# A change to a kernel

A Trainium2 kernel in raw Bass. Each change is traced through the code before it is run; then its result is given, and at the end why.

## The inputs

From the reference program:

~~~python
D_MODEL = 1024
BATCH = 1
SEQ = 512
DEPTH = 1
F32 = jnp.float32
EPS = 1e-6
NEG_INF = -1e30
N_BRANCH = 4
BRANCH_W = D_MODEL // 2
HEAD_DIM = 64
Q_BLOCK = 128
DA_HEADS = BRANCH_W // (2 * HEAD_DIM)
CONV_W = 3
POOL_WINDOWS = (2, 4, 8, 16)
N_POOL = len(POOL_WINDOWS)
POOL_GROUP = BRANCH_W // N_POOL
SW_WINDOW = 128
SW_Q_HEADS = BRANCH_W // HEAD_DIM
SW_KV_HEADS = 2
SW_REP = SW_Q_HEADS // SW_KV_HEADS
PEER_HEADS = 8
PEER_NKEYS = 128
PEER_EXPERTS = PEER_NKEYS * PEER_NKEYS
PEER_DKEY = 256
PEER_TOPK = 16
PEER_CHUNK = 128
COL_SIZES = (
    DA_HEADS * 2 * HEAD_DIM, DA_HEADS * 2 * HEAD_DIM, DA_HEADS * 2 * HEAD_DIM,
    BRANCH_W, BRANCH_W, BRANCH_W,
    BRANCH_W,
    SW_Q_HEADS * HEAD_DIM, SW_KV_HEADS * HEAD_DIM, SW_KV_HEADS * HEAD_DIM,
    N_BRANCH * D_MODEL,
)
IN_COLS = sum(COL_SIZES)
SPLIT_POINTS = tuple(int(v) for v in np.cumsum(COL_SIZES)[:-1])
kernel_name = 'hybrid_gated_parallel_mixers_peer'
_drawn_inputs = setup_inputs
def setup_inputs(seed: int = 0) -> dict:
    key = jax.random.key(seed)
    ks = jax.random.split(key, 24)
    L, D = DEPTH, D_MODEL
    def nrm(k, shape, scale):
        return jax.random.normal(k, shape, F32) * scale
    return {
        'x': nrm(ks[0], (BATCH, SEQ, D), 1.0),
        'c': nrm(ks[1], (BATCH, D), 1.0),
        'w_ada': nrm(ks[2], (L, D, 6 * D), 0.5 * D ** -0.5),
        'b_ada': nrm(ks[3], (L, 6 * D), 0.01),
        'g_norm1': 1.0 + nrm(ks[4], (L, D), 0.02),
        'w_in': nrm(ks[5], (L, D, IN_COLS), D ** -0.5),
        'lam_q1': nrm(ks[6], (L, HEAD_DIM), 0.1),
        'lam_k1': nrm(ks[7], (L, HEAD_DIM), 0.1),
        'lam_q2': nrm(ks[8], (L, HEAD_DIM), 0.1),
        'lam_k2': nrm(ks[9], (L, HEAD_DIM), 0.1),
        'g_subln': 1.0 + nrm(ks[10], (L, 2 * HEAD_DIM), 0.02),
        'conv_w': nrm(ks[11], (L, CONV_W, BRANCH_W), CONV_W ** -0.5),
        'w_pool': nrm(ks[12], (L, N_POOL, POOL_GROUP, POOL_GROUP), POOL_GROUP ** -0.5),
        'pool_scale': 1.0 + nrm(ks[13], (L, BRANCH_W), 0.1),
        'sinks': nrm(ks[14], (L, SW_Q_HEADS), 1.0),
        'w_branch': nrm(ks[15], (L, N_BRANCH, BRANCH_W, D), BRANCH_W ** -0.5),
        'w_o': nrm(ks[16], (L, D, D), D ** -0.5),
        'g_norm2': 1.0 + nrm(ks[17], (L, D), 0.02),
        'w_q': nrm(ks[18], (L, D, PEER_HEADS * PEER_DKEY), D ** -0.5),
        'sub_keys': nrm(ks[19], (L, 2, PEER_NKEYS, PEER_DKEY // 2), (PEER_DKEY // 2) ** -0.5),
        'u_experts': nrm(ks[20], (L, PEER_EXPERTS, D), D ** -0.5),
        'v_experts': nrm(ks[21], (L, PEER_EXPERTS, D), 1.0),
        'g_final': 1.0 + nrm(ks[22], (D,), 0.02),
    }
def setup_inputs(seed=0):
    import zlib
    import numpy as np
    out = dict(_drawn_inputs(seed))
    spreads = {}
    factors = {'g_norm1': 3.394,
     'lam_q1': 64.0,
     'lam_k1': 18.167,
     'lam_q2': 3.318,
     'lam_k2': 200.0,
     'g_subln': 45.376,
     'sinks': 57.88,
     'g_final': 22.689,
     'pool_scale': 7.864,
     'g_norm2': 8.0,
     'w_q': 2.998,
     'sub_keys': 2.97,
     'u_experts': 3.328,
     'v_experts': 2.986}
    for name, (base, spread) in spreads.items():
        noise = np.random.default_rng([zlib.crc32(name.encode()), seed]).standard_normal(out[name].shape)
        drawn = base * np.exp(spread * noise) if base else spread * noise
        out[name] = __import__('jax').numpy.asarray(drawn.astype(out[name].dtype))
    for name, factor in factors.items():
        out[name] = (out[name] * factor).astype(out[name].dtype)
    return out
~~~

## The kernel

This version passes the check below. Parts that the changes do not touch are left out, as marked.

~~~python
from contextlib import ExitStack
import concourse.bass as bass
from concourse import mybir
P = 128
F32 = mybir.dt.float32
F32R = mybir.dt.float32r
BF16 = mybir.dt.bfloat16
U32 = mybir.dt.uint32
ALU = mybir.AluOpType
ACT = mybir.ActivationFunctionType
AX = mybir.AxisListType
EPS = 1e-6
# ... lines 13 to 19 left out
D = 1024
S = 512
TT = S // P
KD = D // P
BW = 256
HALF = D // 2
CB = HALF // P
NBR = 4
HD = 64
HA = 4
IN_COLS = 8448
MIX_BLOCKS = 17
GATE_BLOCKS = 16
ADA_BLOCKS = 6 * D // BW
PH = 8
NK = 128
TOPK = 16
NE = NK * NK
PLAIN = 80
GATED = NE // P - PLAIN
FRONT = 0
AHEAD = GATED + FRONT
# ... lines 42 to 48 left out
        self.sem = sem
# ... lines 50 to 54 left out
KB = 1024
KEEP_AT = 16512
LOW = KEEP_AT + 2 * KB
H_AT, Y_AT, XT_AT, X2_AT, MERGED_AT = LOW, LOW + 32 * KB, LOW + 96 * KB, LOW + 112 * KB, LOW + 128 * KB
class Kit:
    def __init__(self, nc, stack, tag, at):
        self.nc, self.stack, self.tag, self.at = nc, stack, tag, at
    def sb(self, name, shape, dt=F32):
        size = 2 if dt == BF16 else 4
        for n in shape[1:]:
            size *= n
        t = self.nc.alloc_sbuf_tensor_at(f"{self.tag}_{name}", shape, dt, offset=self.at)
        self.at += -(-size // 32) * 32
        return t
    def ps(self, name, shape, dt=F32):
        return self.stack.enter_context(self.nc.psum_tensor(f"{self.tag}_{name}", shape, dt))
    def sem(self, name):
        return self.stack.enter_context(self.nc.semaphore(f"{self.tag}_{name}"))
    def count(self, name):
        return Count(self.sem(name))
# ... lines 75 to 102 left out
def modulate(nc, out, coef, x, bank, ready, engine):
    scale, shift = coef
# ... lines 105 to 112 left out
def phase_condition(nc, a, keep, raw, w_in, space, w_hi_ok, w_lo_ok):
    with ExitStack() as stack:
        k = Kit(nc, stack, "cond", Y_AT)
        ring = [k.sb(f"ada{j}", [P, KD, S]) for j in range(4)]
        rows = k.sb("rows", [P, P])
# ... lines 118 to 157 left out
        def _(sp):
# ... lines 159 to 162 left out
            for j in range(4):
                for half in range(2):
                    ks = slice(4 * half, 4 * half + 4)
# ... lines 166 to 292 left out
def phase_project(nc, a, keep, xt, space, raw, w_in, hi_ok, lo_ok, turned, spent):
    with ExitStack() as stack:
        k = Kit(nc, stack, "proj", XT_AT + 100 * KB)
        parts = weight_parts(space)
# ... lines 297 to 300 left out
        ring = [ka.sb(f"ada{j}", [P, KD, S]) for j in range(2)]
# ... lines 302 to 305 left out
        mm, out_ok = k.sem("mm"), k.sem("out_ok")
# ... lines 307 to 309 left out
        u_in, u_out = [k.sem(f"u_in{j}") for j in range(2)], [k.sem(f"u_out{j}") for j in range(2)]
# ... lines 311 to 346 left out
        def _(act):
            def store(b, j):
                if b == LAST_TURN + 1:
                    act.wait_ge(u_turned, IN_PROJECT)
                    for x in range(2):
                        act.wait_ge(u_out[x], 16 * (IN_PROJECT // 2))
                for m in range(2):
                    act.wait_ge(mm, 2 * b + m + 1)
                    nc.scalar.activation(xt[:, 2 * b + m, :], acc[2 * (j % 2) + m][:, :], ACT.Copy).then_inc(out_ok, 1)
# ... lines 356 to 440 left out
def phase_mix(nc, a, keep, xt, y_hi, y_lo, tanhs, turned, b_first, first_in):
    units = [u for i in range(TT) for u in [("A", i, h) for h in range(HA)] + [("B", i, g) for g in range(2)]]
    NU = len(units)
    with ExitStack() as stack:
# ... lines 445 to 463 left out
        raw = [kg.sb(f"raw{j}", [P, KD, P]) for j in range(2)]
        kg.at = Y_AT + 16 * KB
# ... lines 466 to 469 left out
        kg.at = Y_AT + 48 * KB
# ... lines 471 to 474 left out
        wg = a["w_in"][0].rearrange("(k p) n -> p k n", p=P)[:, :, MIX_BLOCKS * BW:]
        NG = NBR * KD
        names = ("g_in0 g_in1 g_hi g_lo g_mm th_ok th_out0 th_out1 masks small_in vt vn_ok sc stats exped normed tr pt_ok pv o_ok pool_d pw y2_ok conv_ok "
                 "ssq_ok root_ok on_ok yt y0_ok pads subg_ok u_in0 u_in1 u_turned u_out0 u_out1").split()
        sem = {n: k.sem(n) for n in names}
        dve_c, pool_c = k.count("dve_chain"), k.count("pool_chain")
        block = stack.enter_context(nc.Block())
        scale = HD ** -0.5
        def width(u):
            kind, i, _ = u
            return (i + 1) * P if kind == "A" else (P if i == 0 else 2 * P)
        def group(n):
            kind = units[n][0]
# ... lines 488 to 729 left out
        def _(pe):
# ... lines 731 to 740 left out
            def scores(n):
                kind, i, h = units[n]
# ... lines 743 to 748 left out
                for m in range(group(n)):
                    if kind == "A":
                        rows = slice(m * HD, (m + 1) * HD)
                        q, kk = xt[rows, M_AQ + h, qs], xt[rows, M_AK + h, 0:(i + 1) * P]
                    else:
                        rows = slice(m // 2 * HD, (m // 2 + 1) * HD)
# ... lines 755 to 813 left out
def phase_gate(nc, a, keep, xt, y_hi, y_lo, tanhs, m_hi, m_lo, gate1, gate2_row, w_o, wo_in, x2, x_in, b_first, first_in):
    with ExitStack() as stack:
# ... lines 816 to 818 left out
        raw = [k.sb(f"raw{j}", [P, CB, BW]) for j in range(2)]
# ... lines 820 to 823 left out
        gate2 = diag[:, :, :].rearrange("p k n -> p (k n)")
# ... lines 825 to 827 left out
        sem = {n: k.sem(n) for n in names}
# ... lines 829 to 838 left out
                    sp.wait_ge(sem["lo_ok"], s - 1)
# ... lines 840 to 858 left out
        def _(act):
            def split(r, d, wait=True):
                s, j = 4 * r + d, d % 2
                first = isinstance(r, int) and s < 2
                if first:
                    act.wait_ge(first_in[j], 16)
                else:
                    act.wait_ge(sem[f"b_in{j}"], (2 * r + d // 2) * 16)
                if wait:
                    act.wait_ge(sem["mm"], 2 * s - 2)
                nc.scalar.activation(hi[j][:, :, :], (b_first if first else raw)[j][:, :, :], ACT.Copy).then_inc(sem["hi_ok"], 1)
# ... lines 870 to 895 left out
                act.wait_ge(sem["add_ok"], 2 * (4 * (NBR - 2) + d) + 2)
                nc.scalar.activation(m_hi[:, 2 * d:2 * d + 2, :], merged[:, 2 * d:2 * d + 2, :], ACT.Copy, scale=0.5).then_inc(sem["m_hi_ok"], 1)
        @block.vector
        def _(dve):
            def split(r, d):
                dve.wait_ge(sem["hi_ok"], 4 * r + d + 1)
                from_mix = isinstance(r, int) and 4 * r + d < 2
                nc.vector.tensor_tensor(lo[d % 2][:, :, :], (b_first if from_mix else raw)[d % 2][:, :, :], hi[d % 2][:, :, :].bitcast(F32), ALU.subtract).then_inc(sem["lo_ok"], 1)
# ... lines 904 to 911 left out
                    dve.wait_ge(sem["mm"], 2 * s + m + 1)
                    if not first and not (isinstance(r, int) and r == 1 and d == 0):
                        dve.wait_ge(sem["add_ok"], 2 * (s - 4) + m - 1)
# ... lines 915 to 924 left out
                        dve.wait_ge(sem["lo_ok"], 2)
# ... lines 926 to 941 left out
        def _(pool):
            def add(r, d):
# ... lines 944 to 946 left out
                    nc.gpsimd.tensor_tensor(merged[:, c, :], merged[:, c, :], part[m][:, :], ALU.add).then_inc(sem["add_ok"], 1)
# ... lines 948 to 954 left out
                pe.wait_ge(sem["lo_ok"], s + 1)
# ... lines 956 to 962 left out
                    ins.then_inc(sem["mm"], 1)
# ... lines 964 to 977 left out
def phase_out(nc, keep, m_hi, m_lo, gate1, raw, w_in, x2, x_in, ahead):
    with ExitStack() as stack:
# ... lines 980 to 992 left out
        sem = {n: k.sem(n) for n in names}
# ... lines 994 to 1017 left out
        def _(dve):
            for n, (cs, bs) in enumerate(pieces):
                dve.wait_ge(sem["hi_ok"], n + 1)
                nc.vector.tensor_tensor(lo[:, cs, bs], raw[:, cs, bs], hi[:, cs, bs].bitcast(F32), ALU.subtract).then_inc(sem["lo_ok"], 1)
# ... lines 1022 to 1026 left out
            def add(i):
# ... lines 1028 to 1030 left out
                    dve.wait_ge(sem["mm"], n + 1)
# ... lines 1032 to 1055 left out
        def _(pe):
# ... lines 1057 to 1064 left out
            for i in range(TT):
                ts = slice(i * P, (i + 1) * P)
                for b in range(NB):
# ... lines 1068 to 1070 left out
                    for c in range(KD):
                        if i == 0 and (b, c) == (0, 0):
                            pe.wait_ge(sem["lo_ok"], 1)
                        elif i == 0 and c == (0 if b else KD // 2):
                            pe.wait_ge(sem["lo_ok"], b + 2)
                        ins = three(nc, acc[b][:, 0:BW], (m_hi[:, c, ts], m_lo[:, c, ts]), (hi[:, c, bs], lo[:, c, bs]), c == 0, c == KD - 1)
                    ins.then_inc(sem["mm"], 1)
# ... lines 1078 to 1080 left out
def load_queries(sp, a, raw, w_in, b):
    w = a["w_q"][0].rearrange("(q m r) n -> q r m n", q=4, m=KD)
    for x in range(4):
        sp.dma_start(raw[32 * x:32 * x + 32, :, :], w[x, :, :, bass.ds(b * BW, BW)]).then_inc(w_in, 16)
def load_experts(sp, a, raw, u_in, n):
    u = a["u_experts"][0].rearrange("(b m r) (q c) -> b q r m c", m=8, r=32, q=4)
    for q in range(4):
        sp.dma_start(raw[32 * q:32 * q + 32, :, :], u[bass.ds(n, 1), q].rearrange("o r m c -> (o r) m c")).then_inc(u_in, 16)
# ... lines 1089 to 1095 stand in the diff
def largest(nc, src, vals, index, step, fence):
    n = range(len(src))
    for x in n:
        step(nc.vector.max(vals[x][:, 0:8], src[x]), 0.28)
    fence()
# ... lines 1101 to 1112 left out
def phase_query(nc, a, keep, scores, top, topi, ranked, raw, w_in, ahead, spent):
    with ExitStack() as stack:
# ... lines 1115 to 1124 left out
        sem = {n: k.sem(n) for n in names}
# ... lines 1126 to 1128 left out
        def _(sp):
            sp.dma_start(keys[:, :, :], a["sub_keys"][0].rearrange("s n d -> n s d")).then_inc(sem["keys_in"], 16)
            ahead(sp)
            with sp.Fori(1, PH // 2) as i:
                for j in range(2):
                    sp.wait_ge(sem["lo_ok"], 2 * i + j)
# ... lines 1135 to 1139 left out
        def _(act):
            def split(b, j, turn, first=False):
                act.wait_ge(w_in[j], 64 * turn + 64)
                if not first:
                    act.wait_ge(sem["mm"], 2 * b - 2)
                nc.scalar.activation(hi[j][:, :, :], raw[j][:, :, :], ACT.Copy).then_inc(sem["hi_ok"], 1)
            def queries(b, j, first=False):
                for m in range(2):
                    act.wait_ge(sem["mm"], 2 * b + m + 1)
# ... lines 1149 to 1168 left out
        def _(dve):
            def split(b, j):
                dve.wait_ge(sem["hi_ok"], b + 2)
                nc.vector.tensor_tensor(lo[j][:, :, :], raw[j][:, :, :], hi[j][:, :, :].bitcast(F32), ALU.subtract).then_inc(sem["lo_ok"], 1)
# ... lines 1173 to 1178 left out
                nc.vector.tensor_tensor(lo[0][:, ks, :], raw[0][:, ks, :], hi[0][:, ks, :].bitcast(F32), ALU.subtract).then_inc(sem["lo_ok"], 1)
# ... lines 1180 to 1192 left out
        def _(pe):
            def product(b, j, first=False):
                if isinstance(b, int) and b == 0:
                    pe.wait_ge(sem["lo_ok"], 1)
                else:
                    pe.wait_ge(sem["lo_ok"], b + 2)
                for m in range(2):
# ... lines 1200 to 1202 left out
                    for c in range(KD):
                        if first and j == 0 and (m, c) == (0, KD // 2):
                            pe.wait_ge(sem["lo_ok"], 2)
                        ins = three(nc, acc[2 * j + m][:, :], (hi[j][:, c, ms], lo[j][:, c, ms]),
                                    (keep["h_hi"][:, c, :], keep["h_lo"][:, c, :]), c == 0, c == KD - 1)
                    ins.then_inc(sem["mm"], 1)
# ... lines 1209 to 1233 left out
CH = 32
NT = S - P
DT = NT // P
CHUNKS = NT // CH
GTOK = 8
GT = 4
AT0_AT, V_AT = Y_AT + 24 * KB, X2_AT + 76 * KB
FEW_AT = X2_AT + 54 * KB
# ... lines 1242 to 1258 stand in the diff
        hot = [k.sb(f"hot{j}", [P, 3, GTOK, P], BF16) for j in range(2)]
        assert k.at <= AT0_AT
        k.at = Y_AT + 48 * KB
        ut = [k.sb(f"ut{j}", [P, KD, P]) for j in range(2)]
        hi = [k.sb(f"hi{j}", [P, KD, P], F32R) for j in range(2)]
        lo = [k.sb(f"lo{j}", [P, KD, P], F32R) for j in range(2)]
        ao = [k.sb(f"ao{j}", [P, 2, NT]) for j in range(2)]
# ... lines 1266 to 1273 stand in the diff
        upto = k.sb("upto", [P, TOPK, P], BF16)
        key_pairs = k.sb("key_pairs", [P, 2, TOPK, PH, 2], BF16)
        best = k.sb("best", [P, PH, TOPK])
        pos = k.sb("pos", [P, PH, TOPK], U32)
# ... lines 1278 to 1281 left out
        assert k.at <= end
        k.at = end
        sel = few["sel"]
        k.at = FEW_AT + 2 * KB
        z = k.sb("z", [P, TT * PH])
# ... lines 1287 to 1296 stand in the diff
        names = ("iota_ok ut_ok hi_ok lo_ok mm act_ok a_out0 a_out1 step picked exp_ok sel_ok slot_t slot_ok hot_ok g_mm g_ok "
                 "g_out0 g_out1 hf_ok ht_t ht_ok known dot_ok").split()
        sem = {n: k.sem(n) for n in names}
# ... lines 1300 to 1306 stand in the diff
            return raw[j // 2][:, 4 * (j % 2):4 * (j % 2) + 4, :].rearrange("p b (m e) -> p (b m) e", e=P)
        @block.sync
        def _(sp):
# ... lines 1310 to 1318 stand in the diff
            def load_turned(n, j):
                for q in range(4):
                    qs = slice(32 * q, 32 * q + 32)
                    sp.dma_start(raw[j][qs, :, :].rearrange("p b c -> p (b c)"), turned[n, qs, :] if isinstance(n, int) else turned[n, qs, :].rearrange("o p c -> (o p) c")).then_inc(u_in[j], 16)
# ... lines 1323 to 1333 stand in the diff
                    if not (last and x >= UNROLL // 2 - 2):
                        sp.wait_ge(sem["lo_ok"], 2 * n + 2)
# ... lines 1336 to 1347 stand in the diff
            turn(TURNS - 1, True)
            for j in range(2):
                sp.wait_ge(sem[f"a_out{j}"], 16 * TILES // 4)
                sp.wait_ge(sem[f"g_out{j}"], 16 * TURNS)
        @block.scalar
        def _(act):
            def split_hi(t, j, wait=True):
                act.wait_ge(sem["ut_ok"], t + 1)
                if wait:
                    act.wait_ge(sem["mm"], t - 1)
                nc.scalar.activation(hi[j][:, :, :], ut[j][:, :, :], ACT.Copy).then_inc(sem["hi_ok"], 1)
            def split_turned(t, j):
                act.wait_ge(u_in[j // 2], 16 * (t - j) + 64)
                act.wait_ge(sem["mm"], t - 1)
                nc.scalar.activation(hi[j % 2][:, :, :], at_half(j), ACT.Copy).then_inc(sem["hi_ok"], 1)
            def gelu(t, j, first=False):
                act.wait_ge(sem["mm"], t + 1)
                if not first and j % 2 == 0:
                    act.wait_ge(sem[f"a_out{j // 2}"], (t - j) * 4)
                nc.scalar.activation(ao[j // 2][:, j % 2, :], p_s[j % 2][:, 0:NT], ACT.Gelu).then_inc(sem["act_ok"], 1)
# ... lines 1368 to 1375 left out
            for j in range(2):
                nc.scalar.activation(p_h[:, :].rearrange("p (q m r) -> p m q r", q=4, m=KD)[:, 4 * j:4 * j + 4],
                                     p_g[j][:, :, :].rearrange("p m (q r) -> p m q r", q=4), ACT.Copy).then_inc(sem["ht_ok"], 1)
            with act.Fori(1, SOFT_AT // 4) as i:
                plain(i)
            act.wait_ge(sem["picked"], 1)
            nc.scalar.activation(sel[:, 2, :, :], sel[:, 2, :, :], ACT.Exp).then_inc(sem["exp_ok"], 1)
            for t in range(SOFT_AT, PLAIN):
                if t + 1 < PLAIN:
                    split_hi(t + 1, (t + 1) % 2)
                else:
                    split_turned(t + 1, 0)
                gelu(t, t % 4)
            def turn(i, first=False, last=False):
                for x in range(UNROLL):
                    t = PLAIN + i * UNROLL + x
                    if not (last and x == UNROLL - 1):
                        split_turned(t + 1, (x + 1) % 4)
                    chunk = x // 4
                    if x % 4 == 0 and not first:
                        act.wait_ge(sem[f"g_out{chunk}"], 16 * i)
                    for y in range(2):
                        n = 2 * x + y
                        act.wait_ge(sem["g_mm"], 2 * UNROLL * i + n + 1)
                        at = (n % 8) * 4
                        nc.scalar.activation(gs[chunk][:, :, at:at + 4].rearrange("p i t -> p t i"), p_g[n % 4][:, :, :], ACT.Copy).then_inc(sem["g_ok"], 1)
# ... lines 1402 to 1407 left out
        def _(dve):
            def dot(n):
                if n == 0:
                    dve.wait_ge(sem["ht_ok"], 2)
                dve.wait_ge(row_in[n % RING], 16 * (n // RING) + 16)
                row = rows[n % RING][:, :]
                nc.vector.tensor_tensor_reduce(out=row, in0=row, in1=p_h[:, :], scale=1.0, scalar=0.0, op0=ALU.mult, op1=ALU.add,
                                               accum_out=few["dots"][:, n:n + 1]).then_inc(sem["dot_ok"], 1)
            def transposes(t, wait=True):
# ... lines 1417 to 1419 left out
                if j % 2 == 0:
                    dve.wait_ge(u_in[j // 2], (t - j) * 16 + 64)
                if wait:
                    dve.wait_ge(sem["lo_ok"], t - 1)
# ... lines 1424 to 1426 left out
            steps = Count(sem["step"])
# ... lines 1428 to 1440 left out
            nc.vector.tensor_tensor(lo[0][:, :, :], ut[0][:, :, :], hi[0][:, :, :].bitcast(F32), ALU.subtract).then_inc(sem["lo_ok"], 1)
# ... lines 1442 to 1446 left out
            def retrieve(i):
                for s in range(2):
                    rows = both_keys(topi[:, i, :, :])[:, s].rearrange("p h (k o) -> p k h o", o=1)
# ... lines 1450 to 1492 left out
                step(nc.vector.tensor_tensor(sel[:, 0:2, i, :], chosen[:, :, 0, :], chosen[:, :, 1, :], ALU.add), 0.3)
                fence()
            for i in range(EARLY_TILES):
                retrieve(i)
                if i == 0:
                    assert tile[0] <= KNOWN_AT + 1
                    nc.vector.scalar_tensor_tensor(few["idx"][:, :], sel[:, 0, 0, :], float(NK), sel[:, 1, 0, :], ALU.mult, ALU.add).then_inc(sem["known"], 1)
            rank_keys(nc, scores, top, topi, [(i, x) for i in range(EARLY_TILES, TT) for x in range(2 * PH)], step, fence)
            for i in range(EARLY_TILES, TT):
# ... lines 1502 to 1507 stand in the diff
            ev = sel[:, 2, :, :].rearrange("p i (h k) -> p (i h) k", k=TOPK)
            chained(dve, dve_c, nc.vector.reduce_sum(z[:, :], ev, AX.X))
            chained(dve, dve_c, nc.vector.reciprocal(z[:, :], z[:, :]))
            nc.vector.tensor_tensor(ev, ev, z[:, :].rearrange("p (x o) -> p x o", o=1).broadcast_to([P, TT * PH, TOPK]),
                                    ALU.mult).then_inc(sem["sel_ok"], 1)
            for t in range(SOFT_AT + 2, PLAIN):
                transposes(t)
            dve.wait_ge(sem["slot_t"], 3)
            by_slot = [p_g[s][:, 1:, :].rearrange("p i (g t) -> p (i g) t", t=GTOK) for s in range(3)]
# ... lines 1517 to 1525 left out
            nc.vector.tensor_copy(parts[:, :, 2, :, :], twice(rests[1])).then_inc(sem["slot_ok"], 1)
# ... lines 1527 to 1541 left out
        def _(pool):
# ... lines 1543 to 1546 left out
            def split_lo(t, j, wait=True):
                pool.wait_ge(sem["hi_ok"], t + 1)
                if wait:
                    pool.wait_ge(sem["mm"], t - 1)
                nc.gpsimd.tensor_tensor(lo[j][:, :, :], ut[j][:, :, :] if t < PLAIN else at_half(t % 4), hi[j][:, :, :].bitcast(F32), ALU.subtract).then_inc(sem["lo_ok"], 1)
# ... lines 1552 to 1555 left out
            pool.wait_ge(sem["lo_ok"], 1)
# ... lines 1557 to 1565 left out
        def _(pe):
            ident = keep["ident"][:, :]
            def product(t, j, wait=True):
                pe.wait_ge(sem["lo_ok"], t + 1)
                if wait:
                    pe.wait_ge(sem["act_ok"], t - 1)
# ... lines 1572 to 1574 left out
                ins.then_inc(sem["mm"], 1)
# ... lines 1576 to 1588 left out
            pe.wait_ge(sem["ht_ok"], 2)
# ... lines 1590 to 1595 left out
            def turn(i, first=False):
                for x in range(UNROLL):
# ... lines 1598 to 1600 left out
                    for y in range(2):
                        n = 2 * x + y
                        if not (first and n < 4):
                            pe.wait_ge(sem["g_ok"], 2 * UNROLL * i + n - 3)
# ... lines 1605 to 1607 left out
                                ins = nc.tensor.matmul(p_g[n % 4][:, b, :], m[:, 1, t, :], h[:, part, t, :], start=part == 0, stop=part == 2)
                        ins.then_inc(sem["g_mm"], 1)
                    product(PLAIN + i * UNROLL + x, x % 4)
            turn(0, True)
# ... lines 1612 to 1634 stand in the diff
        v_lo.append(k.sb("v_lo1", [P, GT, D], F32R))
        sel = few["sel"]
        sq = k.sb("sq", [P, D])
        k.at = FEW_AT + 2 * KB
        acc = k.sb("acc", [P, TT, D])
        assert k.at <= V_AT
# ... lines 1641 to 1647 stand in the diff
        dve_c = k.count("dve_chain")
# ... lines 1649 to 1655 stand in the diff
            def values(g):
# ... lines 1657 to 1675 stand in the diff
                sp.dma_start(ov[:, i, :], acc[:, i, :]).then_inc(sem["out_ok"], 16)
# ... lines 1677 to 1686 stand in the diff
                for x in range(GT):
                    act.wait_ge(v_in[x], 16 * g + 16)
                    if not first and x == 0:
                        act.wait_ge(sem["mm"], 2 * DT * g - 2 * DT)
                    nc.scalar.activation(v_hi[j][:, x, :], v[:, x, :], ACT.Copy).then_inc(sem["vhi_ok"], 1)
            def weights(g, j):
                act.wait_ge(sem["w_ok"], g)
                nc.scalar.activation(w_hi[j][:, :, :], at[j][:, :, :], ACT.Copy).then_inc(sem["whi_ok"], 1)
            split(0, 0, True)
# ... lines 1696 to 1705 stand in the diff
            for i in range(TT):
                act.wait_ge(sem["ssq_ok"], 2 * i + 2)
                r = root[:, i:i + 1]
                nc.scalar.activation(r, r, ACT.Sqrt, bias=keep["eps"][:, :], scale=DOWN / D).then_inc(sem["root_ok"], 1)
        @block.vector
        def _(dve):
            def low_values(g):
                for x in range(GT):
                    dve.wait_ge(sem["vhi_ok"], GT * g + x + 1)
# ... lines 1715 to 1741 stand in the diff
                    else:
                        dve.wait_ge(sem["whi_ok"], 1)
# ... lines 1744 to 1758 stand in the diff
                chained(dve, dve_c, nc.vector.tensor_tensor_reduce(
                    out=sq[:, :], in0=acc[:, i, :], in1=acc[:, i, :], scale=1.0, scalar=0.0,
                    op0=ALU.mult, op1=ALU.add, accum_out=ssq[:, i:i + 1]))
                rstd_dve_in(nc, sem["ssq_ok"], ssq[:, i:i + 1], fin[:, i:i + 1], root[:, i:i + 1])
            def finish(i):
                dve.wait_ge(sem["root_ok"], i + 1)
# ... lines 1765 to 1771 stand in the diff
                total(i + 1, p_o[i][:, :])
                finish(i)
            finish(TT - 1)
        @block.tensor
        def _(pe):
            def group(g, j, first=False, last=False):
                pe.wait_ge(sem["vlo_ok"], GT * g + GT)
                pe.wait_ge(sem["wlo_ok"], g + 1)
                for n in range(2 * DT):
# ... lines 1781 to 1784 left out
                    ins.then_inc(sem["mm"], 1)
# ... lines 1786 to 1792 left out
def program(nc, a, out, stop=99):
    with ExitStack() as top:
        k = Kit(nc, top, "keep", KEEP_AT)
        keep = {n: k.sb(n, shape) for n, shape in (
            ("ident", [P, P]), ("ones", [P, P]), ("invn", [P, 16]), ("eps", [P, 1]), ("cols", [P, V_ROWS]), ("mod", [P, 48]),
            ("scale1", [P, KD]), ("scale2", [P, KD]), ("csil", [P, KD]), ("neglam", [P, 1]), ("sinks", [P, 8]))}
# ... lines 1799 to 1802 left out
        w_raw, w_in = [kw.sb(f"raw{j}", [P, KD, BW]) for j in range(4)], [kw.sem(f"in{j}") for j in range(4)]
        w_hi_ok, w_lo_ok = kw.sem("hi_ok"), kw.sem("lo_ok")
# ... lines 1805 to 1810 left out
        turned = nc.dram_tensor("turned_experts", [AHEAD // 2, P, 2 * D], F32, kind="Internal").ap()
# ... lines 1812 to 1820 left out
        x2 = Kit(nc, top, "x2", X2_AT).sb("x2", [P, TT, D])
# ... lines 1822 to 1825 left out
        gate1 = kg.sb("row", [P, D])
        gate2_row = nc.dram_tensor("gate2_row", [1, D], F32, kind="Internal").ap()
# ... lines 1828 to 1832 left out
        q_raw, q_in = [kq.sb(f"raw{j}", [P, KD, BW]) for j in range(2)], [kq.sem(f"in{j}") for j in range(2)]
# ... lines 1834 to 1839 left out
        scores = Kit(nc, top, "peer", Y_AT).sb("scores", [P, TT, 2 * PH, NK])
        ku = Kit(nc, top, "u", Y_AT + 32 * KB)
        u_raw, u_in = [ku.sb(f"raw{j}", [P, 8, BW]) for j in range(2)], [ku.sem(f"in{j}") for j in range(2)]
        def first_experts(sp):
            for j in range(2):
                load_experts(sp, a, u_raw[j], u_in[j], j)
        kt = Kit(nc, top, "peer", TOP_AT)
        best_keys = kt.sb("top", [P, TT, 2 * PH, TOPK]), kt.sb("topi", [P, TT, 2 * PH, TOPK], U32)
        assert kt.at <= V_AT
        ranked = kt.count("ranked")
# ... lines 1850 to 1859 stand in the diff
        few = {"idx": kf.sb("idx", [P, NSLOT], U32), "dots": kf.sb("dots", [P, NSLOT]), "wg": kf.sb("wg", [P, NSLOT])}
        assert kf.at <= FEW_AT + 2 * KB
        few["sel"] = Kit(nc, top, "few", X2_AT + 48 * KB).sb("sel", [P, 3, TT, P])
        phase_experts(nc, a, keep, scores, *best_keys, acts, gates, turned, u_raw, u_in, *v_ahead, rows, few)
        if stop <= 7:
            return
        phase_combine(nc, a, keep, acts, gates, gate2_row, x2, out, *v_ahead, rows, few)
_INS = ["x", "c", "w_ada", "b_ada", "g_norm1", "w_in", "lam_q1", "lam_k1", "lam_q2", "lam_k2", "g_subln", "conv_w", "w_pool",
        "pool_scale", "sinks", "w_branch", "w_o", "g_norm2", "w_q", "sub_keys", "u_experts", "v_experts", "g_final"]
# ... lines 1869 to 1883 left out
~~~

## The check

Each version is built for the chip and then run in the instruction-level simulator with its race detector on. The run must end, and the outputs must be finite and agree with the reference within bounds. A version can fail by a data race, a semaphore race, a deadlock, NaN or inf, wrong values, a read of memory that it has not written, or a refusal by the build. The simulator fills memory that was never written with NaN and refuses most reads of bytes that still belong to an earlier tile. The race detector takes semaphore waits and drains, with what follows from them, as order. Queue order serves between TensorE's matmuls and transposes, except in the row-tile case below; on another engine it does not order a compute instruction's write after an earlier compute instruction's read, whatever the distance. It also counts as data races, when nothing orders them, two engines on one PSUM bank and 32-partition quadrant, reads included; two matmuls from different row tiles of one tiling mode into one bank and quadrant; and two Pool instructions in which different Q7 cores both read or both write the same 16 partitions, the cores being counted from each operand's start partition. A wait on an engine's compute instruction covers its earlier compute instructions. Most reads of SBUF or PSUM bytes last written under another tensor's name are refused, padding included.

## Change 1, to the kernel above

~~~diff
--- before.py
+++ after.py
@@ -1089,7 +1089,7 @@
 def gather_rows(nc, to, table, idx, n):
     return nc.gpsimd.indirect_dma_start(to, None, table[0], bass.IndirectOffsetOnAxis(idx[:, n:n + 1], 0))
 def expert_groups(a, acts):
-    return a["v_experts"][0].rearrange("(g x p) d -> g p x d", x=GT, p=P), acts.rearrange("(g x) p t -> g p x t", x=GT)
+    return a["v_experts"][0].rearrange("(g x p) d -> g p x d", x=GT, p=P), acts
 EARLY_HEADS, EARLY_TILES = 6, 3
 RANKED = 5 * EARLY_HEADS * EARLY_TILES * 2
 TOP_AT = X2_AT + 68 * KB
@@ -1242,17 +1242,22 @@
 UNROLL = 8
 RING = 4
 KNOWN_AT = 20
-DOTS_FROM, EARLY_DOTS = 22, 56
+DOTS_FROM, EARLY_DOTS = 22, 46
 DOT_COST = 1.25
 NSLOT = PH * TOPK
+LATE = 32
+SOON = NSLOT - LATE
+LATE_BY = 16
 def dots_by(t):
     plain = PLAIN - DOTS_FROM
     if t < PLAIN:
         return EARLY_DOTS * max(0, t + 1 - DOTS_FROM) // plain
-    return EARLY_DOTS + (NSLOT - EARLY_DOTS) * (t + 1 - PLAIN) // GATED
+    return EARLY_DOTS + (SOON - EARLY_DOTS) * (t + 1 - PLAIN) // GATED
 def rows_by(t):
-    return 0 if t < KNOWN_AT else min(NSLOT, dots_by(t + 1 if t + 1 < PLAIN else t) + RING)
-def phase_experts(nc, a, keep, scores, top, topi, acts, gates, turned, raw, u_in, v, at0, v_in, w_in0, rows, few):
+    return 0 if t < KNOWN_AT else min(SOON, dots_by(t + 1 if t + 1 < PLAIN else t) + RING)
+def gates_of(gates, n):
+    return gates.rearrange("c j (g x) t -> g j c (x t)", x=n)
+def phase_experts(nc, a, keep, scores, top, topi, acts, gates, turned, raw, u_in, v, at0, gt0, gs, ht, v_in, w_in0, rows, few):
     with ExitStack() as stack:
         k = Kit(nc, stack, "u", Y_AT)
         match = [k.sb(f"match{j}", [P, 2, GTOK, P], BF16) for j in range(2)]
@@ -1266,8 +1271,7 @@
         assert k.at <= X2_AT
         k.at = X2_AT + 16 * KB
         gs_at = k.at
-        gs = [k.sb(f"gs{j}", [P, P, CH]) for j in range(2)]
-        end = k.at
+        end = gs_at + 32 * KB
         k.at = gs_at
         cand = k.sb("cand", [P, PH, CANDS])
         chosen = k.sb("chosen", [P, 2, TOPK, P], BF16)
@@ -1287,10 +1291,8 @@
         keys = k.sb("keys", [P, NT // GTOK, 2, GTOK, 2], BF16)
         rest = [k.sb(f"rest{j}", [P, NT]) for j in range(2)]
         iota = k.sb("iota", [P, P], BF16)
+        parts = k.sb("parts", [P, NT // GTOK, 3, GTOK, 2], BF16)
         assert k.at <= TOP_AT
-        k.at = TOP_AT
-        parts = k.sb("parts", [P, NT // GTOK, 3, GTOK, 2], BF16)
-        assert k.at <= V_AT
         p_s = [k.ps(f"s{j}", [P, S]) for j in range(2)]
         p_g = [k.ps(f"g{j}", [P, 4, P]) for j in range(4)]
         p_h = k.ps("h", [P, D])
@@ -1300,7 +1302,6 @@
         row_in = [k.sem(f"row_in{j}") for j in range(RING)]
         dve_c = k.count("dve_chain")
         block = stack.enter_context(nc.Block())
-        au = acts.rearrange("(b x) p t -> b p x t", x=2)
         TILES = NE // P
         TURNS = (TILES - PLAIN) // UNROLL
         def at_half(j):
@@ -1310,9 +1311,10 @@
             def load(n, j):
                 sp.wait_ge(sem["ut_ok"], 2 * n - 2)
                 load_experts(sp, a, raw[j], u_in[j], n)
-            def store(n, j):
-                sp.wait_ge(sem["act_ok"], 2 * n + 2)
-                sp.dma_start(au[n], ao[j][:, :, :]).then_inc(sem[f"a_out{j}"], 16)
+            def store(g, j):
+                sp.wait_ge(sem["act_ok"], GT * g + 2 * j + 2)
+                to = acts[g, :, 2 * j:2 * j + 2, :] if isinstance(g, int) else acts[bass.ds(g, 1), :, 2 * j:2 * j + 2, :].rearrange("o p x t -> (o p) x t")
+                sp.dma_start(to, ao[j][:, :, :]).then_inc(sem[f"a_out{j}"], 16)
             def gates_out(c, j):
                 sp.wait_ge(sem["g_ok"], (c + 1) * (CH // 4))
                 sp.dma_start(gates[c], gs[j][:, :, :]).then_inc(sem[f"g_out{j}"], 16)
@@ -1323,11 +1325,11 @@
             with sp.Fori(0, PLAIN // 4 - 1) as i:
                 for j in range(2):
                     load(2 * i + j + 2, j)
-                    store(2 * i + j, j)
+                    store(i, j)
             for j in range(2):
                 sp.wait_ge(sem["ut_ok"], PLAIN - 2 + 2 * j)
                 load_turned(j, j)
-                store(PLAIN // 2 - 2 + j, j)
+                store(PLAIN // GT - 1, j)
             def turn(i, last=False):
                 for x in range(UNROLL // 2):
                     n = PLAIN // 2 + i * (UNROLL // 2) + x
@@ -1336,12 +1338,16 @@
                         load_turned(bass.ds(i * (UNROLL // 2) + x + 2, 1) if not last else n + 2 - PLAIN // 2, x % 2)
                     if x % 2:
                         gates_out(2 * i + x // 2, x // 2)
-                    store(n, x % 2)
+                    store(PLAIN // GT + i * (UNROLL // GT) + x // 2, x % 2)
                     if last and x == UNROLL // 2 - 2:
                         vv, av = expert_groups(a, acts)
                         sp.dma_start(at0[:, :, :], av[0]).then_inc(w_in0, 16)
-                        sp.wait_ge(sem["lo_ok"], TILES)
+                        for y in range(2):
+                            sp.wait_ge(sem[f"g_out{y}"], 16 * (TURNS - y))
+                        sp.dma_start(gt0[:, 0:CHUNKS - 1, :], gates_of(gates, GT)[0][:, 0:CHUNKS - 1, :]).then_inc(w_in0, 16)
                         for y in range(GT):
+                            if y % 2 == 0:
+                                sp.wait_ge(sem["lo_ok"], TILES - 2 + y)
                             sp.dma_start(v[:, y, :], vv[0][:, y, :]).then_inc(v_in[y], 16)
             with sp.Fori(0, TURNS - 1) as i:
                 turn(i)
@@ -1502,6 +1508,9 @@
                 retrieve(i)
             nc.vector.tensor_copy(z[:, 0:1], sel[:, 2, 0, 0:1]).then_inc(sem["picked"], 1)
             assert tile[0] <= SOFT_AT + 2
+            dve.wait_ge(sem["ht_ok"], 2)
+            dve.wait_ge(steps.sem, steps.n)
+            nc.vector.tensor_copy(ht[:, :], p_h[:, :])
             for t in range(tile[0], SOFT_AT + 2):
                 transposes(t)
             dve.wait_ge(sem["exp_ok"], 1)
@@ -1612,23 +1621,26 @@
             with pe.Fori(1, TURNS) as i:
                 turn(i)
 VRING = 8
+def late_by(g):
+    return LATE * min(g, LATE_BY) // LATE_BY
 def adds_by(g):
-    return NSLOT * g // (NE // P // GT - 1)
-def phase_combine(nc, a, keep, acts, gates, gate2_row, x2, out, v, at0, v_in, w_in0, rows, few):
+    return (NSLOT + LATE) * g // (NE // P // GT - 1) - late_by(g)
+def late_slot(n):
+    return SOON + n
+def phase_combine(nc, a, keep, acts, gates, gate2_row, x2, out, v, at0, gt0, gs, ht, v_in, w_in0, rows, few):
     with ExitStack() as stack:
         k = Kit(nc, stack, "v", LOW)
         v_hi = [k.sb("v_hi0", [P, GT, D], F32R)]
         v_lo = [k.sb("v_lo0", [P, GT, D], F32R)]
-        at1 = k.sb("at1", [P, GT, NT])
-        at = [at0, at1]
-        gt = [k.sb(f"gt{j}", [P, CHUNKS, GT * CH]) for j in range(2)]
+        gt = [k.sb(f"gt{j}", [P, CHUNKS, 2, GT * CH]) for j in range(2)]
+        assert k.at <= AT0_AT
+        kl = Kit(nc, stack, "v", LOW + 32 * KB)
+        gate2, g_fin = kl.sb("gate2", [P, D]), kl.sb("g_fin", [P, D])
+        k.at = Y_AT + 48 * KB
+        w_hi = [k.sb(f"w_hi{j}", [P, GT, NT], F32R) for j in (1, 0)][::-1]
+        w_lo = [k.sb(f"w_lo{j}", [P, GT, NT], F32R) for j in range(2)]
+        at = [at0, k.sb("at1", [P, GT, NT])]
         ssq, fin, root = (k.sb(n, [P, TT]) for n in ("ssq", "fin", "root"))
-        assert k.at <= AT0_AT
-        k.at = Y_AT + 48 * KB
-        w_hi = [k.sb(f"w_hi{j}", [P, GT, NT], F32R) for j in range(2)]
-        w_lo = [k.sb(f"w_lo{j}", [P, GT, NT], F32R) for j in range(2)]
-        gate2 = k.sb("gate2", [P, D])
-        g_fin = k.sb("g_fin", [P, D])
         assert k.at <= X2_AT
         k.at = X2_AT + 16 * KB
         v_hi.append(k.sb("v_hi1", [P, GT, D], F32R))
@@ -1641,7 +1653,7 @@
         ring = [r[:, :] for r in rows] + [acc[:, j, :] for j in range(VRING - RING)]
         p_o = [k.ps(f"o{i}", [P, D]) for i in range(DT)]
         p_a = k.ps("a", [P, D])
-        names = ("w_in1 w0_ok hi0_ok gf_in vhi_ok vlo_ok w_ok whi_ok wlo_ok mm "
+        names = ("w_in1 gt_in0 gt_in1 w0_ok hi0_ok gf_in vhi_ok vlo_ok w_ok whi_ok wlo_ok mm "
                  "ssq_ok root_ok y_ok out_ok dg_ok wg_ok add_ok").split()
         sem = {n: k.sem(n) for n in names}
         row_in = [k.sem(f"row_in{j}") for j in range(VRING)]
@@ -1649,7 +1661,7 @@
         block = stack.enter_context(nc.Block())
         sem |= {"w_in0": w_in0}
         vv, av = expert_groups(a, acts)
-        gv = gates.rearrange("c j (g x) t -> g j c (x t)", x=GT)
+        gv, gv1 = gates_of(gates, 2 * GT), gates_of(gates, GT)[1]
         NG = NE // P // GT
         @block.sync
         def _(sp):
@@ -1657,19 +1669,24 @@
                 for x in range(GT):
                     sp.wait_ge(sem["vlo_ok"], GT * g - GT + x + 1)
                     sp.dma_start(v[:, x, :], vv[g][:, x, :]).then_inc(v_in[x], 16)
-            def weights(g, j):
-                sp.dma_start(at[j][:, :, :], av[g]).then_inc(sem[f"w_in{j}"], 16)
-                sp.dma_start(gt[j][:, :, :], gv[g]).then_inc(sem[f"w_in{j}"], 16)
-            sp.dma_start(gt[0][:, :, :], gv[0]).then_inc(sem["w_in0"], 16)
-            weights(1, 1)
+            def weights(g):
+                sp.dma_start(at[g % 2][:, :, :], av[g]).then_inc(sem[f"w_in{g % 2}"], 16)
+            def gate_pair(i):
+                sp.dma_start(gt[i % 2][:, :, :, :].rearrange("p c y n -> p c (y n)"), gv[i]).then_inc(sem[f"gt_in{i % 2}"], 16)
+            sp.dma_start(gt[0][:, :, 1, :], gv1).then_inc(sem["gt_in0"], 16)
+            weights(1)
             values(1)
+            gate_pair(1)
+            for g in range(2, NG):
+                if g % 2 == 0 and g + 2 < NG:
+                    sp.wait_ge(sem["w_ok"], g - 1)
+                    gate_pair(g // 2 + 1)
+                sp.wait_ge(sem["wlo_ok"], g - 1)
+                weights(g)
+                values(g)
+            sp.wait_ge(sem["w_ok"], NG - 3)
             sp.dma_start(g_fin[:, :], a["g_final"].rearrange("(o d) -> o d", o=1).to_broadcast([P, D])).then_inc(sem["gf_in"], 16)
             sp.dma_start(gate2[:, :], gate2_row.to_broadcast([P, D])).then_inc(sem["gf_in"], 16)
-            with sp.Fori(1, NG // 2) as i:
-                for j in range(2):
-                    sp.wait_ge(sem["wlo_ok"], 2 * i + j - 1)
-                    weights(2 * i + j, j)
-                    values(2 * i + j)
             ov = out[0].rearrange("(i p) d -> p i d", p=P)
             for i in range(TT):
                 sp.wait_ge(sem["y_ok"], i + 1)
@@ -1677,10 +1694,18 @@
             sp.wait_ge(sem["out_ok"], 16 * TT)
         @block.gpsimd
         def _(pool):
-            for n in range(NSLOT):
-                if n >= VRING:
-                    pool.wait_ge(sem["add_ok"], n - VRING + 1)
-                gather_rows(nc, ring[n % VRING], a["v_experts"], few["idx"], n).then_inc(row_in[n % VRING], 16)
+            at_row = 0
+            for g in range(1, NG):
+                for n in range(late_by(g - 1), late_by(g)):
+                    if at_row >= VRING:
+                        pool.wait_ge(sem["add_ok"], at_row - VRING + 1)
+                    gather_rows(nc, ring[at_row % VRING], a["u_experts"], few["idx"], late_slot(n)).then_inc(row_in[at_row % VRING], 16)
+                    at_row += 1
+                for n in range(adds_by(g - 1), adds_by(g)):
+                    if at_row >= VRING:
+                        pool.wait_ge(sem["add_ok"], at_row - VRING + 1)
+                    gather_rows(nc, ring[at_row % VRING], a["v_experts"], few["idx"], n).then_inc(row_in[at_row % VRING], 16)
+                    at_row += 1
         @block.scalar
         def _(act):
             def split(g, j, first=False):
@@ -1696,10 +1721,16 @@
             for x in range(GT):
                 act.wait_ge(sem["w0_ok"], x + 1)
                 nc.scalar.activation(w_hi[0][:, x, :], at[0][:, x, :], ACT.Copy).then_inc(sem["hi0_ok"] if x < GT - 1 else sem["whi_ok"], 1)
-            nc.scalar.activation(few["dots"][:, :], few["dots"][:, :], ACT.Gelu).then_inc(sem["dg_ok"], 1)
+            nc.scalar.activation(few["dots"][:, 0:SOON], few["dots"][:, 0:SOON], ACT.Gelu).then_inc(sem["dg_ok"], 1)
             split(1, 1, True)
             weights(1, 1)
-            with act.Fori(1, NG // 2) as i:
+            with act.Fori(1, LATE_BY // 2 + 1) as i:
+                for j in range(2):
+                    split(2 * i + j, j)
+                    weights(2 * i + j, j)
+            act.wait_ge(sem["add_ok"], LATE + adds_by(LATE_BY - 1))
+            nc.scalar.activation(few["dots"][:, SOON:], few["dots"][:, SOON:], ACT.Gelu).then_inc(sem["dg_ok"], 1)
+            with act.Fori(LATE_BY // 2 + 1, NG // 2) as i:
                 for j in range(2):
                     split(2 * i + j, j)
                     weights(2 * i + j, j)
@@ -1715,27 +1746,36 @@
                     nc.vector.tensor_tensor(v_lo[g % 2][:, x, :], v[:, x, :], v_hi[g % 2][:, x, :].bitcast(F32), ALU.subtract).then_inc(sem["vlo_ok"], 1)
             def weigh(g):
                 j = g % 2
-                dve.wait_ge(sem[f"w_in{j}"], 32 * (g // 2) + 32)
+                i = g // 2
+                dve.wait_ge(sem[f"w_in{j}"], 16 * i + 16 * (2 - j))
+                dve.wait_ge(sem[f"gt_in{i % 2}"], 16 * (i // 2) + 16)
                 x = at[j][:, :, :].rearrange("p x (c t) -> p x c t", t=CH)
-                nc.vector.tensor_tensor(x, x, gt[j][:, :, :].rearrange("p c (x t) -> p x c t", t=CH), ALU.mult).then_inc(sem["w_ok"], 1)
+                nc.vector.tensor_tensor(x, x, gt[i % 2][:, :, j, :].rearrange("p c (x t) -> p x c t", t=CH), ALU.mult).then_inc(sem["w_ok"], 1)
             def low_weights(g):
                 j = g % 2
                 dve.wait_ge(sem["whi_ok"], g + 1)
                 nc.vector.tensor_tensor(w_lo[j][:, :, :], at[j][:, :, :], w_hi[j][:, :, :].bitcast(F32), ALU.subtract).then_inc(sem["wlo_ok"], 1)
-            def add_row(n):
-                dve.wait_ge(row_in[n % VRING], 16 * (n // VRING) + 16)
-                w = few["wg"][:, n:n + 1]
+            def late_dot(at_row, n):
+                dve.wait_ge(row_in[at_row % VRING], 16 * (at_row // VRING) + 16)
+                row = ring[at_row % VRING]
+                nc.vector.tensor_tensor_reduce(out=row, in0=row, in1=ht[:, :], scale=1.0, scalar=0.0, op0=ALU.mult, op1=ALU.add,
+                                               accum_out=few["dots"][:, late_slot(n):late_slot(n) + 1]).then_inc(sem["add_ok"], 1)
+            def add_row(at_row, n):
+                dve.wait_ge(row_in[at_row % VRING], 16 * (at_row // VRING) + 16)
+                w, row = few["wg"][:, n:n + 1], ring[at_row % VRING]
                 if n == 0:
-                    nc.vector.tensor_scalar(p_a[:, :], ring[0], w, None, ALU.mult).then_inc(sem["add_ok"], 1)
+                    nc.vector.tensor_scalar(p_a[:, :], row, w, None, ALU.mult).then_inc(sem["add_ok"], 1)
                 else:
-                    dve.wait_ge(sem["add_ok"], n)
-                    nc.vector.scalar_tensor_tensor(p_a[:, :], ring[n % VRING], w, p_a[:, :], ALU.mult, ALU.add).then_inc(sem["add_ok"], 1)
+                    dve.wait_ge(sem["add_ok"], at_row)
+                    nc.vector.scalar_tensor_tensor(p_a[:, :], row, w, p_a[:, :], ALU.mult, ALU.add).then_inc(sem["add_ok"], 1)
             low_values(0)
             dve.wait_ge(sem["w_in0"], 32)
             for x in range(GT + 1):
                 if x < GT:
-                    o = at[0][:, x, :].rearrange("p (c t) -> p c t", t=CH)
-                    nc.vector.tensor_tensor(o, o, gt[0][:, :, x * CH:(x + 1) * CH], ALU.mult).then_inc(sem["w0_ok"], 1)
+                    o = at[0][:, x, 0:NT - CH].rearrange("p (c t) -> p c t", t=CH)
+                    nc.vector.tensor_tensor(o, o, gt0[:, 0:CHUNKS - 1, x * CH:(x + 1) * CH], ALU.mult)
+                    o = at[0][:, x, NT - CH:]
+                    nc.vector.tensor_tensor(o, o, gs[1][:, x, :], ALU.mult).then_inc(sem["w0_ok"], 1)
                 if x:
                     if x < GT:
                         dve.wait_ge(sem["hi0_ok"], x)
@@ -1744,15 +1784,24 @@
                     ins = nc.vector.tensor_tensor(w_lo[0][:, x - 1, :], at[0][:, x - 1, :], w_hi[0][:, x - 1, :].bitcast(F32), ALU.subtract)
             ins.then_inc(sem["wlo_ok"], 1)
             dve.wait_ge(sem["dg_ok"], 1)
-            nc.vector.tensor_tensor(few["wg"][:, :], few["dots"][:, :], sel[:, 2, 0, :], ALU.mult).then_inc(sem["wg_ok"], 1)
+            nc.vector.tensor_tensor(few["wg"][:, 0:SOON], few["dots"][:, 0:SOON], sel[:, 2, 0, 0:SOON], ALU.mult).then_inc(sem["wg_ok"], 1)
+            at_row = 0
             for g in range(1, NG):
                 weigh(g)
                 low_values(g)
                 low_weights(g)
                 if g == 1:
                     dve.wait_ge(sem["wg_ok"], 1)
+                for n in range(late_by(g - 1), late_by(g)):
+                    late_dot(at_row, n)
+                    at_row += 1
                 for n in range(adds_by(g - 1), adds_by(g)):
-                    add_row(n)
+                    add_row(at_row, n)
+                    at_row += 1
+                if g == LATE_BY + 3:
+                    dve.wait_ge(sem["dg_ok"], 2)
+                    nc.vector.tensor_tensor(few["wg"][:, SOON:], few["dots"][:, SOON:], sel[:, 2, 0, SOON:], ALU.mult).then_inc(sem["wg_ok"], 1)
+                    dve.wait_ge(sem["wg_ok"], 2)
             def total(i, bank):
                 chained(dve, dve_c, nc.vector.tensor_tensor(acc[:, i, :], bank, gate2[:, :], ALU.mult))
                 chained(dve, dve_c, nc.vector.tensor_tensor(acc[:, i, :], acc[:, i, :], x2[:, i, :], ALU.add))
@@ -1765,7 +1814,7 @@
                 rstd_dve_out(nc, dve, dve_c, root[:, i:i + 1], fin[:, i:i + 1])
                 nc.vector.scalar_tensor_tensor(acc[:, i, :], acc[:, i, :], root[:, i:i + 1], g_fin[:, :], ALU.mult, ALU.mult).then_inc(sem["y_ok"], 1)
             dve.wait_ge(sem["gf_in"], 32)
-            dve.wait_ge(sem["add_ok"], NSLOT)
+            dve.wait_ge(sem["add_ok"], NSLOT + LATE)
             total(0, p_a[:, :])
             for i in range(DT):
                 dve.wait_ge(sem["mm"], 2 * DT * (NG - 1) + 2 * i + 2)
@@ -1850,10 +1899,13 @@
         phase_query(nc, a, keep, scores, *best_keys, ranked, q_raw, q_in, first_experts, spent)
         if stop <= 6:
             return
-        acts = nc.dram_tensor("expert_acts", [NE // P, P, NT], F32, kind="Internal").ap()
+        acts = nc.dram_tensor("expert_acts", [NE // P // GT, P, GT, NT], F32, kind="Internal").ap()
         gates = nc.dram_tensor("expert_gates", [CHUNKS, P, P, CH], F32, kind="Internal").ap()
         v0 = Kit(nc, top, "v", Y_AT + 32 * KB)
-        v_ahead = (v0.sb("raw", [P, GT, D]), Kit(nc, top, "at0", AT0_AT).sb("raw", [P, GT, NT]), [v0.sem(f"in{x}") for x in range(GT)], v0.sem("w_in0"))
+        ks = Kit(nc, top, "u", X2_AT + 16 * KB)
+        v_ahead = (v0.sb("raw", [P, GT, D]), Kit(nc, top, "at0", AT0_AT).sb("raw", [P, GT, NT]),
+                   Kit(nc, top, "gt0", Y_AT + 48 * KB).sb("raw", [P, CHUNKS, GT * CH]), [ks.sb(f"gs{j}", [P, P, CH]) for j in range(2)],
+                   Kit(nc, top, "few", X2_AT + 72 * KB).sb("ht", [P, D]), [v0.sem(f"in{x}") for x in range(GT)], v0.sem("w_in0"))
         kr = Kit(nc, top, "rows", V_AT)
         rows = [kr.sb(f"buf{j}", [P, D]) for j in range(RING)]
         kf = Kit(nc, top, "few", FEW_AT)
~~~

### Trace

1. Inventory in diff order.
- `expert_groups` returns `acts` as stored. `EARLY_DOTS` becomes 46; `LATE`=32, `SOON`=96 and `LATE_BY`=16 are new. `dots_by` and `rows_by` stop at 96.
- `gs` leaves `phase_experts` for `program`. `parts` moves below `TOP_AT`.
- `store` writes `acts[g, :, 2j:2j+2]`.
- The last SP turn loads `gt0` on `w_in0` and splits the `lo_ok` wait before `v`.
- DVE copies `p_h` to `ht`.
- Combine: `gt` holds pairs on `gt_in0/1`; `gate2`/`g_fin` overlay `gt[0]`; the two `w_hi` buffers swap and `at1` moves; the SP loop is unrolled.
- Pool gathers 32 late U rows; ACT has a second Gelu; DVE has `late_dot`, renumbered `add_ok` and a second `wg` product.

2. Space. In combine, `v_hi0`+`v_lo0` take 32 KB and `gt` takes 2 × 12·2·128·4 = 24576 B, ending at LOW+56 KB. `AT0_AT` is Y_AT+24 KB, the same address, so `<=` holds by equality; all sizes are multiples of 32. From Y_AT+48 KB: `w_hi` 12288, `w_lo` 12288, `at1` 6144 and three 32 B statistics make 30816, against 32768. `parts` is 48·3·8·2·2 = 4608; with `z` 128, `keys` 3072, `rest` 3072 and `iota` 256 the total is 11136, within the 12288 up to `TOP_AT`. All fit.

3. Stores of `acts`. The old wait was 2n+2 with n = 2g+j; the new one is 4g+2j+2, the same. First trips: g=0, j=0,1 wait 2 and 4. After the loop g=19 waits 78 and 80. Last turn: i=5, x=3 gives g=20+10+1=31, j=1, wait 128. Each `a_out` still totals 32 stores. The slices are [P,2,384] like `ao`; merging the size-one `o` with `p` is legal.

4. Does the `gt0` load read gates not yet stored? TURNS=6. At x=2 of the last turn `gates_out` has issued chunk 10, so `g_out0` reaches 96; `g_out1` has five stores, 80. The waits are `16 * (TURNS - y)`: 96 and 80. Chunks 0..10 have landed, exactly what `0:CHUNKS - 1` reads. Chunk 11 comes from `gs[1]` in SBUF. No wait depends on a later SP line: chunk 10 needs `g_ok` 88, which comes from earlier ACT work.

5. Does `gt0` (Y_AT+48..54 KB) overwrite live `ut`? `ut` serves t<80 only. SP has just waited `act_ok` 126 in `store`; behind that stand `mm`, `lo_ok`, `hi_ok` and `ut_ok` of those tiles. This closes through that chain.

6. `v` over `raw`. y=0,1 lie on raw0, whose last tiles are 124 and 125; `lo_ok`≥126 covers Pool's reads and, through `hi_ok`, ACT's. y=2,3 lie on raw1 and wait 128. Can SP hang there? Tile 126's Gelu needs `a_out1` 496, the 31 stores already issued; ACT needs `g_out1` 80, already met. No cycle.

7. `ht` at X2_AT+72 KB lies on `topi` (`TOP_AT` is +68 KB, `top` takes 4 KB). DVE reads `topi` in `retrieve`, then writes `ht`, and queue order does not serve. Question: what orders it? `dve.wait_ge(steps.sem, steps.n)` comes after the final `step(...)` of the last `retrieve`, and a wait covers earlier instructions. `p_h` is ready by `ht_ok` 2. `parts` (4608 B) would have run into `ht`, but it was moved. No printed later line reads `topi`. VectorE reading PSUM fp32 is legal.

8. First group in combine. `o` is [P,11,32] against `gt0[:, 0:11, 32x:32x+32]`, then [P,32] against `gs[1][:, x, :]`. `w0_ok` sits on the second instruction and covers the first. The wait for `w_in0` 32 counts the `at0` and `gt0` loads together, both complete.

9. Overlays there. `v_lo1` lies on `gs1`. DVE reads `gs[1]`, then writes `v_lo1` in `low_values(1)`. Between them, ACT waits `w0_ok` 4, increments `whi_ok`, and DVE takes `dve.wait_ge(sem["whi_ok"], 1)`: ordered. `v_hi1` lies on `gs0`, last read by a DMA whose `g_out` SP awaited before the phase ended. `w_hi[1]`, allocated first, lies on `gt0`; ACT writes it after `w_ok` 1, from `weigh(1)`, which follows all `gt0` reads. `[::-1]` restores the list order.

10. Gate pairs. g=2: wait `w_ok` 1, pair 2 into `gt[0]`, whose half 1 was read by `weigh(1)`. g=4: wait 3, pair 3 into `gt[1]`. g=28: wait 27, pair 15 into `gt[1]` after groups 26, 27. The `gt_in` targets are 16 for pairs 0 and 1, 32 for pair 2, 128 for pair 15. Only one load per semaphore is ever outstanding. `gt[0][:, :, 0]` of pair 0 is unwritten, and g=0 never reads it. The 256 columns split as two groups of 128, matching `y n`.

11. `weights(g)`: `wlo_ok`≥g-1 means group g-2 is finished with `at`. Targets: g=1 16, g=2 16+32=48, g=3 32, g=31 256. These agree with the loads. `gate2`/`g_fin` wait `w_ok` 29: `weigh(29)` is the last reader of `gt[0]` (pair 14), while pair 15 uses `gt[1]`. Closed.

12. Rows. `late_by` is 2g to g=16. `adds_by`: g=1 3, g=15 77-30=47, g=16 82-32=50, g=19 98-32=66, g=31 160-32=128. Pool and DVE walk the same order. At g=1 at_row 0,1 are dots and 2 is add n=0; n=1 waits `add_ok` 3. Pool at_row 8 waits 1, freeing slot 0; last at_row 159 waits 152. `row_in` targets follow at_row//8. Each late dot writes its own `dots` column.

13. Second Gelu. It waits 32+47=79: by g=16 there are 30+47=77, plus the two final dots is 79. ACT reaches it after group 17. DVE's g=16 needs only `vhi_ok`, `whi_ok` through 16, already issued, and `weights(17)` needs `w_ok` 17, reached after DVE's g=16 rows. DVE waits `dg_ok` 2 at the end of g=19, needing groups 18 and 19 from ACT after the Gelu, which needs nothing later. `wg_ok` 2 precedes the first add of n≥96, at g=25 (97). No hang. The first Gelu touches columns 0..95 only, disjoint from late columns.

14. Dot budget: `dots_by(79)`=46, `dots_by(127)`=96. The experts-phase loops that consume these counts, and `step`'s cost accounting behind `assert tile[0] <= SOFT_AT + 2`, are left out; they remain a residual risk.

15. Weighing. Neither a count nor an overlay has turned up a fault. The riskiest access is the write of `ht` over `topi` on the same engine, closed by `dve.wait_ge(steps.sem, steps.n)`; next is `gs[1]` under `v_lo1`, closed by the `whi_ok` wait. The forecast is a pass, with the unseen dot loops the main doubt.

Verdict before the run: it passes the check (chance of passing: 82 in 100).

### Result

The version passed the check. It also gave the right result on a Trainium2 chip.

## Why change 1 passed

A near version failed with a data race:

~~~text
PsumBankConflict: PSUM bank conflict (core 0): Activation READ(u_h) and the earlier DVE READ(u_h) both use PSUM bank 6, partitions 0-31, and nothing orders them: the earlier instruction is DVE instruction #1331 and engine Activation is only synchronized with DVE instructions through #1330.
[cut]
~~~

From that version to this one:

~~~diff
--- before.py
+++ after.py
@@ -1387,5 +1387,4 @@
             act.wait_ge(sem["picked"], 1)
             nc.scalar.activation(sel[:, 2, :, :], sel[:, 2, :, :], ACT.Exp).then_inc(sem["exp_ok"], 1)
-            nc.scalar.activation(ht[:, :], p_h[:, :], ACT.Copy)
             for t in range(SOFT_AT, PLAIN):
                 if t + 1 < PLAIN:
@@ -1510,4 +1509,7 @@
             nc.vector.tensor_copy(z[:, 0:1], sel[:, 2, 0, 0:1]).then_inc(sem["picked"], 1)
             assert tile[0] <= SOFT_AT + 2
+            dve.wait_ge(sem["ht_ok"], 2)
+            dve.wait_ge(steps.sem, steps.n)
+            nc.vector.tensor_copy(ht[:, :], p_h[:, :])
             for t in range(tile[0], SOFT_AT + 2):
                 transposes(t)
~~~

The place most easily broken is the new read of `p_h` that fills `ht`. `p_h` also feeds every `dot`, through `in1=p_h[:, :]` on the Vector engine. The Scalar engine's only printed accesses to it are the two writes that raise `ht_ok`.

This version copies with `nc.vector.tensor_copy(ht[:, :], p_h[:, :])` after `dve.wait_ge(sem["ht_ok"], 2)`. The copy and the dots then share one engine and cannot meet as two engines on a bank, and the Scalar writes are awaited.

The near version instead put `nc.scalar.activation(ht[:, :], p_h[:, :], ACT.Copy)` after the `exp_ok` increment. The Scalar engine's last wait before it was for `picked`, while the Vector engine could go on to dots. Its message reports exactly that: an Activation read of `u_h` and DVE instruction #1331's read, bank 6, with Activation synchronized only through #1330. #1331 is likely a `dot`; the message does not name its operation.

The rule comes from the check and the message: two engines on one bank and quadrant need an order, reads included. The Trainium skill's PSUM page agrees, with measured errors and wrong data for Scalar and Vector reads together; the near version on a chip is not run.

On the Vector engine the copy also needs an order after the reads of `topi` in `retrieve`, because `ht` overlays `topi`; `dve.wait_ge(steps.sem, steps.n)` gives it. Whether the `fence()` that ends `retrieve` already did is not printed.

The trace in hindsight. The forecast was right. Step 7 decided the part about `ht`: its address lies on `topi`, and the `steps.sem` wait orders the earlier reads. It checked that `p_h` was ready and that a Vector read of PSUM is legal, but never asked which other engine might be on that bank, the risk the near version's run shows. Step 14 left the dot loops and `step`'s cost accounting open as left-out lines; the pass settles, for the check, that the build's assertion held and the outputs agreed.

To carry over. When a change adds a read of a PSUM tile that another engine still reads, check read against read by bank and quadrant: keep both reads on one engine, or see that something orders them, such as a wait that covers the other engine's last access.
